# A change to a kernel

A Trainium2 kernel in raw Bass for eight cores. Each change is traced through the code before it is run; then its result is given, and at the end why.

## The inputs

From the reference program:

~~~python
D_MODEL = 1024
BATCH = 8
SEQ = 2048
DEPTH = 1
CHUNK = 64
D_PLE = 256
D_A = 512
H_A = 4
DK_A = D_A // H_A
DV_A = D_A // H_A
D_B = 512
H_B = 4
DK_B = (D_B // 2) // H_B
DV_B = D_B // H_B
GLA_RANK = 16
GLA_TAU = 16
NORM_EPS = 1e-6
IN_WIDTHS = (D_A, D_A, D_A, D_A,
             H_B * DK_B, H_B * DK_B, D_B, D_B,
             GLA_RANK,
             D_MODEL, D_MODEL)
D_IN = 4 * D_A + 2 * H_B * DK_B + 2 * D_B + GLA_RANK + 2 * D_MODEL
def setup_inputs(seed: int = 0) -> dict:
    key = jax.random.key(seed)
    ks = jax.random.split(key, 18)
    f32 = jnp.float32
    nrm = lambda k, shape, s: jax.random.normal(k, shape, f32) * s
    return {
        "x": nrm(ks[0], (BATCH, SEQ, D_MODEL), 1.0),
        "p": nrm(ks[1], (DEPTH, BATCH, SEQ, D_PLE), 1.0),
        "w_in": nrm(ks[2], (DEPTH, D_MODEL, D_IN), D_MODEL ** -0.5),
        "lb_logits": nrm(ks[3], (DEPTH + 1, D_A), 0.5),
        "w_gla_up": nrm(ks[4], (DEPTH, GLA_RANK, H_B * DK_B), GLA_RANK ** -0.5),
        "b_gla": nrm(ks[5], (DEPTH, H_B * DK_B), 0.1),
        "norm_pre": 1.0 + nrm(ks[6], (DEPTH, D_MODEL), 0.02),
        "norm_post": 1.0 + nrm(ks[7], (DEPTH, D_MODEL), 0.02),
        "head_norm_a": 1.0 + nrm(ks[8], (DEPTH, D_A), 0.02),
        "head_norm_b": 1.0 + nrm(ks[9], (DEPTH, D_B), 0.02),
        "w_branch_a": nrm(ks[10], (DEPTH, D_A, D_MODEL), D_A ** -0.5),
        "w_branch_b": nrm(ks[11], (DEPTH, D_B, D_MODEL), D_B ** -0.5),
        "w_out": nrm(ks[12], (DEPTH, D_MODEL, D_MODEL), D_MODEL ** -0.5),
        "w_ple": nrm(ks[13], (DEPTH, D_PLE, D_MODEL), D_PLE ** -0.5),
        "w_ple_gate": nrm(ks[14], (DEPTH, D_MODEL, D_MODEL), D_MODEL ** -0.5),
        "norm_ple": 1.0 + nrm(ks[15], (DEPTH, D_MODEL), 0.02),
    }
~~~

## The kernel

This version passes the check below. Parts that the changes do not touch are left out, as marked.

~~~python
import contextlib
import numpy as np
import concourse.bass as bass
import concourse.mybir as mybir
from concourse.alu_op_type import AluOpType as ALU
from concourse.bass_utils import run_bass_kernel_spmd
F32 = mybir.dt.float32
BF16 = mybir.dt.bfloat16
AF = mybir.ActivationFunctionType
T = 2048
D = 1024
NT = 16
NS = 4
DIN = 5648
EPS = 1e-6
class Arena:
    def __init__(self, nc, name, nbytes, ap=None):
        self.words = nbytes // 4
        if ap is None:
            self.t = nc.alloc_sbuf_tensor(name, [128, self.words], F32)
            self.ap = self.t.ap()
        else:
            self.ap = ap
        self.off = 0
        self.hi = 0
        self.last = (0, 0)
    def sub(self, rng):
        off, words = rng
        return Arena(None, None, words * 4, ap=self.ap[:, off:off + words])
    def mark(self):
        return self.off
    def reset(self, m):
        self.off = m
# ... lines 34 to 52 left out
def mm_acc(pe, out, pairs):
    n = len(pairs)
    for i, (l, r) in enumerate(pairs):
        ins = pe.matmul(out, lhsT=l, rhs=r, start=(i == 0), stop=(i == n - 1))
    return ins
def build_nc():
    nc = bass.Bass("TRN2", target_bir_lowering=False)
    def din(name, shape):
        return nc.dram_tensor(name, list(shape), F32, kind="ExternalInput").ap()
    x_d = din("x", [T, D])
    p_d = din("p", [T, 256])
    win_d = din("w_in", [D, DIN])
    wa_d = din("w_a", [512, D])
# ... lines 66 to 80 left out
    out_d = nc.dram_tensor("out", [T, D], F32, kind="ExternalOutput").ap()
# ... lines 82 to 87 left out
    with contextlib.ExitStack() as st:
        ar = Arena(nc, "arena", 206 * 1024)
        banks = [st.enter_context(nc.psum_tensor("bank%d" % i, [128, 512], F32)) for i in range(8)]
        def sem(name):
            return st.enter_context(nc.semaphore(name))
        def bankf(i):
            return banks[i][:]
        def bankb(i):
            return banks[i][:].bitcast(BF16)
# ... lines 97 to 131 left out
        st0 = [a0.alloc([4], F32) for _ in range(2)]
        tmp = [[ar.alloc([512], F32) for _ in range(6)] for _ in range(2)]
        qTs = [ar.alloc([4, 512], BF16) for _ in range(2)]
        kTs = [ar.alloc([4, 512], BF16) for _ in range(2)]
# ... lines 136 to 167 left out
        x1T = [ax.alloc([8, 128], BF16) for _ in range(2)]
        psb = [ax.alloc([256], F32) for _ in range(2)]
        pb = [ax.alloc([256], BF16) for _ in range(2)]
        pT = [ax.alloc([2, 128], BF16) for _ in range(2)]
        junkCs = [ao.alloc([512], BF16) for _ in range(4)]
# ... lines 173 to 183 left out
        d_xc = [sem("d_xc%d" % i) for i in range(2)]
        d_pc = [sem("d_pc%d" % i) for i in range(2)]
        d_out = [sem("d_out%d" % i) for i in range(2)]
        g_const, v_lbd, a_lbt, v_c, a_lnc, v_const = [
            sem(n) for n in ("g_const", "v_lbd", "a_lbt", "v_c", "a_lnc", "v_const")]
        a_xsq, a_xln, a_xrs, v_hb, p_htr, v_hT = [
            sem(n) for n in ("a_xsq", "a_xln", "a_xrs", "v_hb", "p_htr", "v_hT")]
        p_q, p_f, p_a16, p_z, a_aT, a_tq, a_tf, a_ln, a_E, a_N = [
            sem(n) for n in ("p_q", "p_f", "p_a16", "p_z", "a_aT", "a_tq", "a_tf", "a_ln", "a_E", "a_N")]
        v_sc, v_qg, v_ec, v_qT, v_kT, g_qz, g_kz = [
            sem(n) for n in ("v_sc", "v_qg", "v_ec", "v_qT", "v_kT", "g_qz", "g_kz")]
# ... lines 195 to 201 left out
        p_y, a_ysq, v_ys, v_ym, g_yr, v_yo, g_x1, a_x1b, p_xtr, a_x1T = [
            sem(n) for n in ("p_y", "a_ysq", "v_ys", "v_ym", "g_yr", "v_yo", "g_x1", "a_x1b", "p_xtr", "a_x1T")]
        g_pb, p_ptr, a_pT, p_e, a_esq, v_es, v_em, g_er, v_en, p_gt, a_gt, v_ge, v_out = [
            sem(n) for n in ("g_pb", "p_ptr", "a_pT", "p_e", "a_esq", "v_es", "v_em", "g_er", "v_en", "p_gt", "a_gt",
                             "v_ge", "v_out")]
        def blocks(S):
            return [4 * S + b for b in range(4)] if S < 4 else [16 + 2 * (S - 4) + b for b in range(2)]
        def block_of(j):
            return (j // 4, j % 4) if j < 16 else (4 + (j - 16) // 2, (j - 16) % 2)
        def ready(S):
            return blocks(S)[-1] + 1
        def prep_at(S, tt):
            if S + 1 < 4:
                return blocks(S + 1)[tt]
            if S + 1 < 8 and tt % 2 == 0:
                return blocks(S + 1)[tt // 2]
            return None
        def finished_at(S, tt):
            if S + 1 < 4:
                return blocks(S + 1)[tt - 1:tt + 1] if tt % 2 else []
            if S + 1 < 8:
                return [prep_at(S, tt)] if tt % 2 == 0 else []
            return []
        block = st.enter_context(nc.Block())
        @block.sync
        def _(sp):
            sp.dma_start(out=gpre_bc, in_=gpre_d.partition_broadcast(128).rearrange("p a b -> p (a b)")).then_inc(d_gpre, 16)
            sp.dma_start(out=xs[0], in_=x_d[0:128, :]).then_inc(d_x[0], 16)
            sp.dma_start(out=xs[1], in_=x_d[128:256, :]).then_inc(d_x[1], 16)
            sp.dma_start(out=xs[2], in_=x_d[256:384, :]).then_inc(d_x[2], 16)
            sp.dma_start(out=sm_lbl, in_=lbl_d).then_inc(d_lbl, 16)
            sp.dma_start(out=mask01, in_=mask01_d).then_inc(d_m01, 16)
            sp.dma_start(out=maskbd, in_=maskbd_d).then_inc(d_mbd, 16)
            sp.dma_start(out=hna, in_=hna_d).then_inc(d_hna, 16)
            sp.dma_start(out=hnb, in_=hnb_d).then_inc(d_hnb, 16)
            sp.dma_start(out=bgl, in_=bgl_d).then_inc(d_bgl, 16)
            for t in range(3, NT):
                sp.wait_ge(v_hb, t - 2)
                sp.dma_start(out=xs[t % 3], in_=x_d[t * 128:(t + 1) * 128, :]).then_inc(d_x[t % 3], 16)
            for k in range(8):
                if k >= 2:
                    if k % 2 == 0:
                        sp.wait_ge(g_wab, k // 2)
                    else:
                        sp.wait_ge(v_wab, k // 2)
                src = wa_v[:, k, :] if k < 4 else wb_v[:, k - 4, :]
                sp.dma_start(out=stage[k % 2], in_=src).then_inc(d_stg[k % 2], 16)
            sp.wait_ge(p_v, 32)
            sp.wait_ge(p_g, 32)
            sp.dma_start(out=gpost_bc, in_=gpost_d.partition_broadcast(128).rearrange("p a b -> p (a b)")).then_inc(d_gpost, 16)
            sp.wait_ge(v_on, 32)
            sp.wait_ge(g_on, 32)
            sp.wait_ge(g_Sb, 63)
            sp.wait_ge(a_oT, 32)
            sp.dma_start(out=gple_bc, in_=gple_d.partition_broadcast(128).rearrange("p a b -> p (a b)")).then_inc(d_gple, 16)
            sp.wait_ge(p_ob, 32)
            for t in range(NT):
                if t >= 2:
                    sp.wait_ge(v_out, 2 * (t - 1))
                    sp.dma_start(out=out_d[(t - 2) * 128:(t - 1) * 128, :], in_=yo[t % 2]).then_inc(d_out[t % 2], 16)
                    sp.wait_ge(g_pb, t - 1)
                sp.dma_start(out=xsC[t % 2], in_=x_d[t * 128:(t + 1) * 128, :]).then_inc(d_xc[t % 2], 16)
                sp.dma_start(out=psb[t % 2], in_=p_d[t * 128:(t + 1) * 128, :]).then_inc(d_pc[t % 2], 16)
            for t in range(NT - 2, NT):
                sp.wait_ge(v_out, 2 * (t + 1))
                sp.dma_start(out=out_d[t * 128:(t + 1) * 128, :], in_=yo[t % 2]).then_inc(d_out[t % 2], 16)
            sp.wait_ge(d_out[0], 16 * 8)
            sp.wait_ge(d_out[1], 16 * 8)
        @block.gpsimd
        def _(pool):
            pool.dma_start(out=ident, in_=ident_d).then_inc(d_ident, 16)
            pool.dma_start(out=wup[0:16, :], in_=wup_d).then_inc(d_wup, 16)
            pool.memset(epsc, EPS)
            pool.memset(onec, 1.0)
            pool.memset(nhalf, -0.5).then_inc(g_const, 1)
            for i in range(4):
                pool.dma_start(out=bufX[:, :, i * 512:(i + 1) * 512],
                               in_=win_v[:, :, i * 512:(i + 1) * 512]).then_inc(d_wA[i], 16)
            def pow_rstd(G):
                st4 = st4s[G % 2]
                pool.wait_ge(v_ms, G + 1)
                pool.tensor_tensor(out=st4[:, 8:12], in0=st4[:, 4:8], in1=nhalf[:, 0:4], op=ALU.pow).then_inc(g_pw, 1)
            def gate_o(G):
                pool.wait_ge(v_on, G + 1)
                pool.wait_ge(v_G, G + 1)
                if G >= 2:
                    pool.wait_ge(p_tro, G - 1)
                pool.tensor_tensor(out=onbs[G % 2], in0=on1.rearrange("p h c -> p (h c)"), in1=Gs[G % 2],
                                   op=ALU.mult).then_inc(g_on, 1)
            def state_out(S, tt, c):
                nblk = 4 if S < 4 else 2
                cg = 2 * (4 * S + tt) + c
                cl8 = 2 * tt + c
                pool.wait_ge(v_T, cg + 1)
                if cg >= 1:
                    pool.wait_ge(p_oi, cg)
                ebc = ecs[S % 3][:, 0:nblk, cl8:cl8 + 1].to_broadcast([128, nblk, 128])
                pool.tensor_tensor(out=Sbs[(cg + 1) % 2][:, 0:nblk, :], in0=Tts[cg % 2][:, 0:nblk, :], in1=ebc,
                                   op=ALU.mult).then_inc(g_Sb, 1)
            for S in range(8):
                for tt in range(4):
                    G = 4 * S + tt
                    if S == 1 and tt == 0:
                        pool.wait_ge(v_hT, NT)
                        for i, (c0_, w) in enumerate([(0, 512), (512, 512), (1024, 512), (1536, 16)]):
                            pool.dma_start(out=bufY[:, :, c0_:c0_ + w],
                                           in_=win_v[:, :, 2048 + c0_:2048 + c0_ + w]).then_inc(d_wB[i], 16)
                    if S == 3 and tt == 0:
                        pool.wait_ge(p_oi, 24)
                        pool.memset(qTs[0], 0.0).then_inc(g_qz, 1)
                    if S == 4 and tt == 0:
                        pool.wait_ge(p_oi, 32)
                        pool.memset(qTs[1], 0.0).then_inc(g_qz, 1)
                        pool.wait_ge(p_pst, 32)
                        for i in range(2):
                            pool.memset(kts[i], 0.0).then_inc(g_kz, 1)
                    if S == 5 and tt == 0:
                        for i in range(4):
                            pool.dma_start(out=bufX[:, :, i * 512:(i + 1) * 512],
# ... lines 321 to 328 left out
            gate_o(31)
            pool.wait_ge(v_const, 1)
            pool.wait_ge(p_v, 32)
            pool.wait_ge(p_g, 32)
            for k in range(0, 8, 2):
                pool.wait_ge(d_stg[0], 16 * (k // 2 + 1))
                sc = hna2[:, k:k + 1] if k < 4 else hnb2[:, k - 4:k - 3]
                pool.tensor_scalar(out=Wab[:, k, :], in0=stage[0], scalar1=sc, scalar2=0.0,
                                   op0=ALU.mult, op1=ALU.add).then_inc(g_wab, 1)
            def out_weights():
                for i in range(2):
                    pool.dma_start(out=Wout[:, :, i * 512:(i + 1) * 512],
                                   in_=wout_v[:, :, i * 512:(i + 1) * 512]).then_inc(d_wout[i], 16)
                pool.dma_start(out=Wple, in_=wple_v).then_inc(d_wple, 16)
            for u in range(32):
                s, fb = divmod(u, 8)
                if u == 0:
                    pool.wait_ge(p_tro, 32)
                    pool.wait_ge(p_pst, 64)
                    pool.wait_ge(v_on, 32)
                    pool.wait_ge(a_oT, 32)
                    out_weights()
                pool.wait_ge(v_ya, u + 1)
                pool.wait_ge(v_yb, u + 1)
                pool.tensor_tensor(out=ypT[:, fb, s * 512:(s + 1) * 512], in0=tas[u % 2], in1=tbs[u % 2],
                                   op=ALU.add).then_inc(g_yp, 1)
            pool.wait_ge(p_zb, 32)
            for i in range(2):
                pool.dma_start(out=Wg[:, :, i * 512:(i + 1) * 512],
                               in_=wg_v[:, :, i * 512:(i + 1) * 512]).then_inc(d_wg[i], 16)
            for t in range(NT):
                sl = t % 2
                sC = stC[sl]
                pool.wait_ge(d_pc[sl], 16 * (t // 2 + 1))
                if t >= 2:
                    pool.wait_ge(p_ptr, t - 1)
                pool.tensor_copy(out=pb[sl], in_=psb[sl]).then_inc(g_pb, 1)
                pool.wait_ge(v_ym, t + 1)
                pool.tensor_tensor(out=sC[:, 4:5], in0=sC[:, 3:4], in1=nhalf[:, 0:1], op=ALU.pow).then_inc(g_yr, 1)
                pool.wait_ge(v_em, t + 1)
                pool.tensor_tensor(out=sC[:, 12:13], in0=sC[:, 11:12], in1=nhalf[:, 0:1], op=ALU.pow).then_inc(g_er, 1)
                pool.wait_ge(v_yo, 2 * (t + 1))
                pool.wait_ge(d_xc[sl], 16 * (t // 2 + 1))
                pool.tensor_tensor(out=xsC[sl], in0=xsC[sl], in1=yo[sl], op=ALU.add).then_inc(g_x1, 1)
        @block.scalar
        def _(act):
            act.wait_ge(v_lbd, 1)
            act.activation(out=lbt, in_=lbd, func=AF.Tanh, scale=0.5).then_inc(a_lbt, 1)
            act.wait_ge(v_c, 1)
            act.activation(out=lnc1, in_=c1, func=AF.Ln).then_inc(a_lnc, 1)
            act.wait_ge(g_const, 1)
            for t in range(NT):
                s0 = st0[t % 2]
                act.wait_ge(d_x[t % 3], 16 * (t // 3 + 1))
                if t >= 1:
                    act.wait_ge(a_xsq, t)
                if t >= 2:
                    act.wait_ge(v_hb, t - 1)
                act.activation(out=junk0, in_=xs[t % 3], func=AF.Square, accum_out=s0[:, 0:1]).then_inc(a_xsq, 1)
                act.wait_ge(a_xsq, t + 1)
                act.activation(out=s0[:, 1:2], in_=s0[:, 0:1], func=AF.Ln, scale=1.0 / D,
                               bias=epsc[:, 0:1]).then_inc(a_xln, 1)
                act.wait_ge(a_xln, t + 1)
                act.activation(out=s0[:, 2:3], in_=s0[:, 1:2], func=AF.Exp, scale=-0.5).then_inc(a_xrs, 1)
            def gates_tanh(j):
                t1, t2 = tmp[j % 2][0:2]
                act.wait_ge(p_q, j + 1)
                if j >= 2:
                    act.wait_ge(v_qT, j - 1)
                    act.wait_ge(v_kT, j - 1)
                act.activation(out=t1, in_=bankf(0), func=AF.Tanh, scale=0.5).then_inc(a_tq, 1)
                act.wait_ge(p_f, j + 1)
                act.activation(out=t2, in_=bankf(1), func=AF.Tanh, scale=0.5).then_inc(a_tf, 1)
            def log_f(j):
                t2, t3 = tmp[j % 2][1:3]
                b = block_of(j)[1]
                act.wait_ge(a_tf, j + 1)
                if j >= 2:
                    act.wait_ge(v_sc, j - 1)
                act.wait_ge(v_c, 1)
                act.activation(out=t3, in_=t2, func=AF.Ln, scale=c1[:, b:b + 1], bias=c0[:, b:b + 1]).then_inc(a_ln, 1)
            def copy_aT(S):
                act.wait_ge(p_a16, S - 3)
                act.activation(out=aTs[S % 2][0:16, :], in_=bankf(4)[0:16, :], func=AF.Copy).then_inc(a_aT, 1)
            def gate_exp(j):
                t1 = tmp[j % 2][0]
                b = block_of(j)[1]
                act.wait_ge(p_z, j - 15)
                act.wait_ge(v_qT, j - 1)
                act.wait_ge(v_const, 1)
                act.activation(out=t1, in_=bankf(4), func=AF.Exp, scale=-1.0, bias=nbgl[:, b:b + 1]).then_inc(a_tf, 1)
            def log_alpha(j):
                t1, t3 = tmp[j % 2][0], tmp[j % 2][2]
                act.wait_ge(a_tf, j + 1)
                act.wait_ge(v_sc, j - 1)
                act.activation(out=t3, in_=t1, func=AF.Ln, bias=onec[:, 0:1]).then_inc(a_ln, 1)
            def decays(j):
                t4, Ebt, Enb = tmp[j % 2][3:6]
                b = block_of(j)[1]
                act.wait_ge(v_sc, j + 1)
                if j >= 2:
                    act.wait_ge(v_qT, j - 1)
                    act.wait_ge(v_kT, j - 1)
                if j < 16:
                    act.activation(out=Ebt, in_=t4, func=AF.Exp).then_inc(a_E, 1)
                    act.activation(out=Enb, in_=t4, func=AF.Exp, scale=-1.0, bias=lnc1[:, b:b + 1]).then_inc(a_N, 1)
                else:
                    act.activation(out=Ebt, in_=t4, func=AF.Exp, scale=-1.0 / 16).then_inc(a_E, 1)
                    act.activation(out=Enb, in_=t4, func=AF.Exp, scale=1.0 / 16).then_inc(a_N, 1)
            def copy_v(G):
                act.wait_ge(p_v, G + 1)
                if G >= 2:
                    act.wait_ge(p_pst, 2 * (G - 1))
                act.activation(out=vbfs[G % 2], in_=bankf(2), func=AF.Copy).then_inc(a_v, 1)
            def tanh_g(G):
                act.wait_ge(p_g, G + 1)
                if G >= 2:
                    act.wait_ge(v_G, G - 1)
                act.activation(out=tgs[G % 2], in_=bankf(2), func=AF.Tanh, scale=0.5).then_inc(a_tg, 1)
            def copy_kt(S, G):
                kt = kts[G % 2]
                nblk = 4 if S < 4 else 2
                tpk = bankb(3)[:, 0:nblk * 128].rearrange("p (b c) -> p b c", b=nblk)
                act.wait_ge(p_trk, G + 1)
                if G >= 2:
                    act.wait_ge(p_pst, 2 * (G - 1))
                if S < 4:
                    act.activation(out=kt, in_=tpk, func=AF.Copy).then_inc(a_kt, 1)
                else:
                    act.wait_ge(g_kz, 2)
                    ktv = kt.rearrange("p (b h) c -> p b h c", h=2)
                    act.activation(out=ktv[:, :, 0, 0:64], in_=tpk[:, :, 0:64], func=AF.Copy)
                    act.activation(out=ktv[:, :, 1, 64:128], in_=tpk[:, :, 64:128], func=AF.Copy).then_inc(a_kt, 1)
            def squares_o(G):
                op_ = bankf(5).rearrange("p (h c) -> p h c", h=4)
                st4 = st4s[G % 2]
                act.wait_ge(p_oi, 2 * G + 2)
                if G >= 1:
                    act.wait_ge(a_sq, G)
                if G >= 2:
                    act.wait_ge(v_ms, G - 1)
                for h in range(4):
                    ins = act.activation(out=junk4[:, h, :], in_=op_[:, h, :], func=AF.Square,
                                         accum_out=st4[:, h:h + 1])
                ins.then_inc(a_sq, 1)
            def copy_oT(G):
                oT = oTa if G < 16 else oTb
                tl = slice((G % 16) * 128, (G % 16 + 1) * 128)
                tpo = bankb(7)[:, 512:1024].rearrange("p (b c) -> p b c", b=4)
                act.wait_ge(p_tro, G + 1)
                act.activation(out=oT[:, :, tl], in_=tpo, func=AF.Copy).then_inc(a_oT, 1)
            act.wait_ge(a_lnc, 1)
            for j0 in (0, 2):
                gates_tanh(j0)
                gates_tanh(j0 + 1)
                log_f(j0)
                log_f(j0 + 1)
                decays(j0)
                decays(j0 + 1)
            for S in range(8):
                for tt in range(4):
                    G = 4 * S + tt
                    j = prep_at(S, tt)
                    if S >= 3 and S < 7 and tt == 0:
                        copy_aT(S + 1)
                    if G > 0:
                        squares_o(G - 1)
                    copy_v(G)
                    copy_kt(S, G)
                    if j is not None and j < 16:
                        gates_tanh(j)
                    if j is not None and j >= 16:
                        gate_exp(j)
                    tanh_g(G)
                    for i in finished_at(S, tt):
                        if i < 16:
                            log_f(i)
                        else:
                            log_alpha(i)
                    for i in finished_at(S, tt):
                        decays(i)
                    if G > 0:
                        copy_oT(G - 1)
            squares_o(31)
            copy_oT(31)
            act.wait_ge(g_on, 32)
            act.wait_ge(p_tro, 32)
            for u in range(32):
                b0 = 4 * (u % 2)
                act.wait_ge(p_za, u + 1)
                if u >= 2:
                    act.wait_ge(g_yp, u - 1)
                act.activation(out=tas[u % 2], in_=bankf(b0), func=AF.Sigmoid).then_inc(a_za, 1)
                act.wait_ge(p_zb, u + 1)
                act.activation(out=tbs[u % 2], in_=bankf(b0 + 1), func=AF.Sigmoid).then_inc(a_zb, 1)
            def cast_x1(t):
                act.wait_ge(g_x1, t + 1)
                if t >= 2:
                    act.wait_ge(p_xtr, t - 1)
                act.activation(out=x1b[t % 2], in_=xsC[t % 2], func=AF.Copy).then_inc(a_x1b, 1)
            def gate_rows(t):
                act.wait_ge(p_xtr, t + 1)
                if t >= 2:
                    act.wait_ge(p_gt, 2 * (t - 1))
                act.activation(out=x1T[t % 2], in_=bankb(7).rearrange("p (k c) -> p k c", k=8),
                               func=AF.Copy).then_inc(a_x1T, 1)
                for hf in range(2):
                    act.wait_ge(p_gt, 2 * t + hf + 1)
                    if t >= 2:
                        act.wait_ge(v_ge, 2 * (t - 2) + hf + 1)
                    act.activation(out=tgC[t % 2][:, hf * 512:(hf + 1) * 512], in_=bankf(hf),
                                   func=AF.Sigmoid).then_inc(a_gt, 1)
            for t in range(NT):
                sl = t % 2
                sC = stC[sl]
                if t > 0:
                    cast_x1(t - 1)
                for hf in range(2):
# ... lines 547 to 549 left out
                    if t >= 2:
                        act.wait_ge(v_ys, t - 1)
                    act.activation(out=junkCs[hf], in_=bankf(4 + hf), func=AF.Square,
                                   accum_out=sC[:, hf:hf + 1]).then_inc(a_ysq, 1)
                act.wait_ge(p_ptr, t + 1)
                if t >= 2:
                    act.wait_ge(p_e, 2 * (t - 1))
                act.activation(out=pT[sl], in_=bankb(6)[:, 0:256].rearrange("p (k c) -> p k c", k=2),
                               func=AF.Copy).then_inc(a_pT, 1)
                for hf in range(2):
                    act.wait_ge(p_e, 2 * t + hf + 1)
                    if t >= 1:
                        act.wait_ge(a_esq, 2 * t - 1 + hf)
                    if t >= 2:
                        act.wait_ge(v_es, t - 1)
                    act.activation(out=junkCs[2 + hf], in_=bankf(2 + hf), func=AF.Square,
                                   accum_out=sC[:, 8 + hf:9 + hf]).then_inc(a_esq, 1)
                if t > 0:
                    gate_rows(t - 1)
            cast_x1(NT - 1)
            gate_rows(NT - 1)
        @block.vector
        def _(dve):
            dve.wait_ge(d_lbl, 16)
            dve.tensor_tensor(out=lbd, in0=sm_lbl[:, 0:4], in1=sm_lbl[:, 4:8], op=ALU.subtract).then_inc(v_lbd, 1)
            dve.wait_ge(a_lbt, 1)
            dve.tensor_scalar(out=c0, in0=lbt, scalar1=0.25, scalar2=0.75, op0=ALU.mult, op1=ALU.add)
            dve.tensor_scalar(out=c1, in0=lbt, scalar1=-0.25, scalar2=0.25, op0=ALU.mult,
                              op1=ALU.add).then_inc(v_c, 1)
            dve.wait_ge(d_bgl, 16)
            dve.tensor_scalar(out=nbgl, in0=bgl, scalar1=-1.0, scalar2=None, op0=ALU.mult)
            dve.wait_ge(d_hna, 16)
            dve.tensor_scalar(out=hna2, in0=hna, scalar1=0.5, scalar2=None, op0=ALU.mult)
            dve.wait_ge(d_hnb, 16)
            dve.tensor_scalar(out=hnb2, in0=hnb, scalar1=0.5, scalar2=None, op0=ALU.mult).then_inc(v_const, 1)
            def copy_hT(t):
                dve.wait_ge(p_htr, t + 1)
                dve.tensor_copy(out=hT[:, :, t * 128:(t + 1) * 128],
                                in_=bankb(6 + t % 2).rearrange("p (k c) -> p k c", k=8)).then_inc(v_hT, 1)
            dve.wait_ge(d_gpre, 16)
            for t in range(NT):
                dve.wait_ge(a_xrs, t + 1)
                if t >= 2:
                    dve.wait_ge(p_htr, t - 1)
                dve.scalar_tensor_tensor(out=hb[t % 2], in0=xs[t % 3], scalar=st0[t % 2][:, 2:3], in1=gpre_bc,
                                         op0=ALU.mult, op1=ALU.mult).then_inc(v_hb, 1)
                if t >= 1:
                    copy_hT(t - 1)
            copy_hT(NT - 1)
            def silu_q(j):
                t1 = tmp[j % 2][0]
                dve.wait_ge(a_tq, j + 1)
                dve.scalar_tensor_tensor(out=t1, in0=t1, scalar=1.0, in1=bankf(0), op0=ALU.add,
                                         op1=ALU.mult).then_inc(v_qg, 1)
            def scan(j):
                t3, t4 = tmp[j % 2][2:4]
                dve.wait_ge(a_ln, j + 1)
                if j >= 2:
                    dve.wait_ge(a_N, j - 1)
                dve.tensor_tensor_scan(out=t4, data0=mask01, data1=t3, initial=0.0, op0=ALU.mult,
                                       op1=ALU.add).then_inc(v_sc, 1)
            def q_and_k(j):
                S, b = block_of(j)
                t1, t2, t3, t4, Ebt, Enb = tmp[j % 2]
                qT, kT = qTs[S % 2], kTs[S % 2]
                dve.wait_ge(a_E, j + 1)
# ... lines 616 to 622 left out
                if j < 16:
                    dve.wait_ge(v_qg, j + 1)
                    dve.scalar_tensor_tensor(out=qT[:, b, :], in0=t1, scalar=-0.5 * 128 ** -0.5, in1=Ebt,
                                             op0=ALU.mult, op1=ALU.mult).then_inc(v_qT, 1)
                    dve.wait_ge(a_N, j + 1)
                    dve.scalar_tensor_tensor(out=kT[:, b, :], in0=t2, scalar=-1.0, in1=Enb, op0=ALU.add,
                                             op1=ALU.mult).then_inc(v_kT, 1)
                else:
                    dve.wait_ge(p_q, j + 1)
                    dve.wait_ge(g_qz, min(S - 3, 2))
                    dve.scalar_tensor_tensor(out=qT[0:64, 2 * b, :], in0=bankf(0)[0:64, :], scalar=64 ** -0.5,
                                             in1=Ebt[0:64, :], op0=ALU.mult, op1=ALU.mult)
                    dve.scalar_tensor_tensor(out=qT[64:128, 2 * b + 1, :], in0=bankf(0)[64:128, :],
                                             scalar=64 ** -0.5, in1=Ebt[64:128, :], op0=ALU.mult,
                                             op1=ALU.mult).then_inc(v_qT, 1)
                    dve.wait_ge(p_f, j + 1)
                    dve.wait_ge(a_N, j + 1)
                    dve.tensor_tensor(out=kT[:, b, :], in0=bankf(1), in1=Enb, op=ALU.mult).then_inc(v_kT, 1)
            def mask_scores(G):
                scp = bankf(4).rearrange("p (h c) -> p h c", h=4)
                dve.wait_ge(p_sc, G + 1)
                if G >= 2:
                    dve.wait_ge(p_oi, 2 * (G - 1))
                dve.tensor_tensor(out=smks[G % 2], in0=scp, in1=maskbd.unsqueeze(1).to_broadcast([128, 4, 128]),
                                  op=ALU.mult).then_inc(v_smk, 1)
            def silu_g(G):
                dve.wait_ge(a_tg, G + 1)
                if G >= 2:
                    dve.wait_ge(g_on, G - 1)
                dve.scalar_tensor_tensor(out=Gs[G % 2], in0=tgs[G % 2], scalar=1.0, in1=bankf(2), op0=ALU.add,
                                         op1=ALU.mult).then_inc(v_G, 1)
            def state(S, tt, c):
                nblk = 4 if S < 4 else 2
# ... lines 656 to 670 left out
                for b in range(nblk):
                    ins = dve.scalar_tensor_tensor(out=Tts[cg % 2][:, b, :], in0=Tts[(cg + 1) % 2][:, b, :],
                                                   scalar=ecp[:, b, pcol:pcol + 1], in1=pp[:, b, :], op0=ALU.mult,
                                                   op1=ALU.add)
                ins.then_inc(v_T, 1)
            def mean_sq(G):
                st4 = st4s[G % 2]
                dve.wait_ge(a_sq, G + 1)
                if G >= 2:
                    dve.wait_ge(v_on, G - 1)
                dve.tensor_scalar(out=st4[:, 4:8], in0=st4[:, 0:4], scalar1=1.0 / 128, scalar2=EPS, op0=ALU.mult,
                                  op1=ALU.add).then_inc(v_ms, 1)
            def norm_o(G):
                st4 = st4s[G % 2]
                dve.wait_ge(g_pw, G + 1)
                if G >= 1:
                    dve.wait_ge(g_on, G)
                dve.tensor_tensor(out=on1, in0=bankf(5).rearrange("p (h c) -> p h c", h=4),
                                  in1=st4[:, 8:12].unsqueeze(2).to_broadcast([128, 4, 128]),
                                  op=ALU.mult).then_inc(v_on, 1)
            dve.wait_ge(d_m01, 16)
            dve.wait_ge(d_mbd, 16)
            for j0 in (0, 2):
                silu_q(j0)
                silu_q(j0 + 1)
                scan(j0)
                scan(j0 + 1)
                q_and_k(j0)
                q_and_k(j0 + 1)
            for S in range(8):
                for tt in range(4):
                    G = 4 * S + tt
# ... lines 703 to 706 left out
                    if G > 0:
                        norm_o(G - 1)
                    if j is not None and j < 16:
                        silu_q(j)
                    silu_g(G)
# ... lines 712 to 722 left out
            for k in range(1, 8, 2):
                dve.wait_ge(d_stg[1], 16 * (k // 2 + 1))
                sc = hna2[:, k:k + 1] if k < 4 else hnb2[:, k - 4:k - 3]
                dve.tensor_scalar(out=Wab[:, k, :], in0=stage[1], scalar1=sc, scalar2=None,
                                  op0=ALU.mult).then_inc(v_wab, 1)
            for u in range(32):
                b0 = 4 * (u % 2)
                dve.wait_ge(a_za, u + 1)
                dve.wait_ge(p_oa, u + 1)
                dve.tensor_tensor(out=tas[u % 2], in0=tas[u % 2], in1=bankf(b0 + 2), op=ALU.mult).then_inc(v_ya, 1)
                dve.wait_ge(a_zb, u + 1)
                dve.wait_ge(p_ob, u + 1)
                dve.tensor_tensor(out=tbs[u % 2], in0=tbs[u % 2], in1=bankf(b0 + 3), op=ALU.mult).then_inc(v_yb, 1)
            def gated_rows(t):
                sl = t % 2
                for hf in range(2):
                    hs = slice(hf * 512, (hf + 1) * 512)
                    dve.wait_ge(a_gt, 2 * t + hf + 1)
                    dve.wait_ge(v_en, 2 * t + hf + 1)
                    dve.tensor_tensor(out=en[sl][:, hs], in0=tgC[sl][:, hs], in1=en[sl][:, hs],
                                      op=ALU.mult).then_inc(v_ge, 1)
                    dve.wait_ge(v_ge, 2 * t + hf + 1)
                    dve.wait_ge(g_x1, t + 1)
                    dve.tensor_tensor(out=yo[sl][:, hs], in0=en[sl][:, hs], in1=xsC[sl][:, hs],
                                      op=ALU.add).then_inc(v_out, 1)
            dve.wait_ge(d_gpost, 16)
            dve.wait_ge(d_gple, 16)
            dve.wait_ge(p_ob, 32)
            for t in range(NT):
                sl = t % 2
                sC = stC[sl]
                dve.wait_ge(a_ysq, 2 * (t + 1))
                dve.tensor_tensor(out=sC[:, 2:3], in0=sC[:, 0:1], in1=sC[:, 1:2], op=ALU.add).then_inc(v_ys, 1)
                dve.wait_ge(v_ys, t + 1)
                dve.tensor_scalar(out=sC[:, 3:4], in0=sC[:, 2:3], scalar1=1.0 / D, scalar2=EPS, op0=ALU.mult,
                                  op1=ALU.add).then_inc(v_ym, 1)
                dve.wait_ge(a_esq, 2 * (t + 1))
                dve.tensor_tensor(out=sC[:, 10:11], in0=sC[:, 8:9], in1=sC[:, 9:10], op=ALU.add).then_inc(v_es, 1)
                dve.wait_ge(v_es, t + 1)
                dve.tensor_scalar(out=sC[:, 11:12], in0=sC[:, 10:11], scalar1=1.0 / D, scalar2=EPS, op0=ALU.mult,
                                  op1=ALU.add).then_inc(v_em, 1)
                for hf in range(2):
                    hs = slice(hf * 512, (hf + 1) * 512)
                    dve.wait_ge(g_yr, t + 1)
                    if t >= 2:
                        dve.wait_ge(d_out[sl], 16 * (t // 2))
                    dve.scalar_tensor_tensor(out=yo[sl][:, hs], in0=bankf(4 + hf), scalar=sC[:, 4:5],
                                             in1=gpost_bc[:, hs], op0=ALU.mult, op1=ALU.mult).then_inc(v_yo, 1)
                for hf in range(2):
                    hs = slice(hf * 512, (hf + 1) * 512)
                    dve.wait_ge(g_er, t + 1)
                    if t >= 2:
                        dve.wait_ge(v_out, 2 * (t - 2) + hf + 1)
                    dve.scalar_tensor_tensor(out=en[sl][:, hs], in0=bankf(2 + hf), scalar=sC[:, 12:13],
                                             in1=gple_bc[:, hs], op0=ALU.mult, op1=ALU.mult).then_inc(v_en, 1)
                if t > 0:
                    gated_rows(t - 1)
            gated_rows(NT - 1)
        @block.tensor
        def _(pe):
            pe.wait_ge(d_ident, 16)
            for t in range(NT):
                tpb = bankb(6 + t % 2).rearrange("p (k c) -> p k c", k=8)
                pe.wait_ge(v_hb, t + 1)
                if t >= 2:
                    pe.wait_ge(v_hT, t - 1)
                for k in range(8):
                    ins = pe.transpose(out=tpb[:, k, :], in_=hb[t % 2][:, k * 128:(k + 1) * 128], identity=ident)
                ins.then_inc(p_htr, 1)
            def cols(S):
                return (0, 512, 1024, 1536, bufX) if S < 4 else (0, 256, 512, 1024, bufY)
            def q_proj(j):
                S, b = block_of(j)
                c, W = cols(S)[0] + b * 128, cols(S)[4]
                tok = slice((S % 4) * 512, (S % 4 + 1) * 512)
                if j < 16:
                    pe.wait_ge(v_hT, 4 * (S + 1))
                    pe.wait_ge(d_wA[0], 16)
                    if j >= 1:
# ... lines 802 to 807 left out
            def f_proj(j):
# ... lines 809 to 815 left out
                else:
                    pe.wait_ge(d_wB[0], 16)
                    pe.wait_ge(a_tf, 16)
                    pe.wait_ge(v_kT, j)
                mm_acc(pe, bankf(1), [(W[:, k, c:c + 128], hT[:, k, tok]) for k in range(8)]).then_inc(p_f, 1)
            def a16_proj(S):
                tok = slice((S % 4) * 512, (S % 4 + 1) * 512)
                pe.wait_ge(d_wB[3], 16)
                pe.wait_ge(v_smk, 4 * (S - 1))
                mm_acc(pe, bankf(4)[0:16, :], [(bufY[:, k, 1536:1552], hT[:, k, tok])
                                               for k in range(8)]).then_inc(p_a16, 1)
            def z_proj(j):
                S, b = block_of(j)
                pe.wait_ge(a_aT, S - 3)
                pe.wait_ge(d_wup, 16)
                if b == 0:
                    pe.wait_ge(v_smk, 4 * (S - 1) + 1)
                else:
                    pe.wait_ge(v_smk, 4 * (S - 1) + 3)
                pe.matmul(bankf(4), lhsT=wup[0:16, b * 128:(b + 1) * 128], rhs=aTs[S % 2][0:16, :], start=True,
                          stop=True).then_inc(p_z, 1)
            def v_proj(S, G):
                c, W = cols(S)[2], cols(S)[4]
                tl = slice((G % 16) * 128, (G % 16 + 1) * 128)
                pe.wait_ge(d_wA[2] if S < 4 else d_wB[1], 16)
                if G >= 1:
                    pe.wait_ge(v_G, G)
                mm_acc(pe, bankf(2), [(hT[:, k, tl], W[:, k, c:c + 512]) for k in range(8)]).then_inc(p_v, 1)
            def g_proj(S, G):
                c, W = cols(S)[3], cols(S)[4]
                tl = slice((G % 16) * 128, (G % 16 + 1) * 128)
                pe.wait_ge(d_wA[3] if S < 4 else d_wB[2], 16)
                pe.wait_ge(a_v, G + 1)
                mm_acc(pe, bankf(2), [(hT[:, k, tl], W[:, k, c:c + 512]) for k in range(8)]).then_inc(p_g, 1)
            def k_rows(S, tt):
                G = 4 * S + tt
                nblk = 4 if S < 4 else 2
                tl = slice(tt * 128, (tt + 1) * 128)
                tpk = bankb(3)[:, 0:nblk * 128].rearrange("p (b c) -> p b c", b=nblk)
                pe.wait_ge(v_kT, ready(S))
                if G >= 1:
                    pe.wait_ge(a_kt, G)
                for b in range(nblk):
                    ins = pe.transpose(out=tpk[:, b, :], in_=kTs[S % 2][:, b, tl], identity=ident)
                ins.then_inc(p_trk, 1)
            def scores(S, tt):
                G = 4 * S + tt
# ... lines 863 to 875 left out
            def o_intra(S, tt):
                G = 4 * S + tt
                op_ = bankf(5).rearrange("p (h c) -> p h c", h=4)
                pe.wait_ge(v_smk, G + 1)
                pe.wait_ge(a_v, G + 1)
                if G >= 1:
                    pe.wait_ge(v_on, G)
                for h in range(4):
                    ins = pe.matmul(op_[:, h, :], lhsT=smks[G % 2][:, h, :], rhs=vbfs[G % 2][:, h * 128:(h + 1) * 128],
                                    start=(h == 0), stop=False, skip_group_check=True)
                if G % 16 == 0:
                    ins.then_inc(p_oi, 1)
            def o_inter(S, tt, c):
                G = 4 * S + tt
# ... lines 890 to 896 left out
                for h in range(4):
                    b = h if S < 4 else h // 2
                    ins = pe.matmul(op_[pr, h, :], lhsT=qTs[S % 2][:, h, cl], rhs=Sbs[cg % 2][:, b, :], start=False,
                                    stop=(c == 1 and h == 3), skip_group_check=True)
                ins.then_inc(p_oi, 1)
            def state(S, tt, c):
                G = 4 * S + tt
# ... lines 904 to 915 left out
            def o_cols(G):
                tpo = bankb(7)[:, 512:1024].rearrange("p (b c) -> p b c", b=4)
                pe.wait_ge(g_on, G + 1)
                if G >= 1:
                    pe.wait_ge(a_oT, G)
                for h in range(4):
                    ins = pe.transpose(out=tpo[:, h, :], in_=onbs[G % 2][:, h * 128:(h + 1) * 128], identity=ident)
                ins.then_inc(p_tro, 1)
            def a16_before(S, tt):
                return min(S - 2, 4)
            def gate_logits_before(S, tt):
                return 2 * (S - 3) + (tt + 1) // 2 if S < 7 else 8
# ... lines 928 to 930 left out
            for S in range(8):
                for tt in range(4):
                    G = 4 * S + tt
                    j = prep_at(S, tt)
                    if S >= 3 and S < 7 and tt == 0:
                        a16_proj(S + 1)
                    v_proj(S, G)
                    k_rows(S, tt)
                    scores(S, tt)
                    if j is not None:
                        q_proj(j)
                        if j >= 16:
# ... lines 943 to 946 left out
                    state(S, tt, 0)
                    if j is not None:
                        f_proj(j)
                    if G > 0:
# ... lines 951 to 954 left out
            for u in range(32):
# ... lines 956 to 959 left out
                if u == 0:
                    pe.wait_ge(a_tq, 16)
                if u == 1:
                    pe.wait_ge(v_smk, 32)
# ... lines 964 to 987 left out
            def gate_proj(t):
                sl = t % 2
                tpx = bankb(7).rearrange("p (k c) -> p k c", k=8)
                pe.wait_ge(a_x1b, t + 1)
                if t >= 1:
                    pe.wait_ge(a_x1T, t)
                for k in range(8):
                    ins = pe.transpose(out=tpx[:, k, :], in_=x1b[sl][:, k * 128:(k + 1) * 128], identity=ident)
                ins.then_inc(p_xtr, 1)
                for hf in range(2):
# ... lines 998 to 1005 left out
            for t in range(NT):
# ... lines 1007 to 1014 left out
                tpp = bankb(6)[:, 0:256].rearrange("p (k c) -> p k c", k=2)
                pe.wait_ge(g_pb, t + 1)
                if t >= 1:
                    pe.wait_ge(a_pT, t)
                for k in range(2):
                    ins = pe.transpose(out=tpp[:, k, :], in_=pb[sl][:, k * 128:(k + 1) * 128], identity=ident)
                ins.then_inc(p_ptr, 1)
                for hf in range(2):
                    pe.wait_ge(a_pT, t + 1)
# ... lines 1024 to 1032 left out
def _consts():
    ident = np.eye(128, dtype=np.float32)
    j = np.arange(128)[:, None]
    i = np.arange(128)[None, :]
    maskbd = ((j <= i) & ((j // 64) == (i // 64))).astype(np.float32)
    m01 = np.ones((128, 512), np.float32)
    m01[:, ::64] = 0.0
    return ident, maskbd, m01
# ... lines 1041 to 1073 left out
_NC_CACHE = {}
def kernel(x, p, w_in, lb_logits, w_gla_up, b_gla, norm_pre, norm_post, head_norm_a, head_norm_b,
           w_branch_a, w_branch_b, w_out, w_ple, w_ple_gate, norm_ple):
    in_maps = make_in_maps(x, p, w_in, lb_logits, w_gla_up, b_gla, norm_pre, norm_post, head_norm_a, head_norm_b,
                           w_branch_a, w_branch_b, w_out, w_ple, w_ple_gate, norm_ple)
    if "nc" not in _NC_CACHE:
        _NC_CACHE["nc"] = build_nc()
    nc = _NC_CACHE["nc"]
    res = run_bass_kernel_spmd(nc, in_maps, core_ids=list(range(8)))
    out = np.stack([np.asarray(r["out"]) for r in res.results], axis=0).astype(np.float32)
    return out
~~~

## The check

Each version is built for the chip and then run in the instruction-level simulator with its race detector on. The run must end, and the outputs must be finite and agree with the reference within bounds. A version can fail by a data race, a semaphore race, a deadlock, NaN or inf, wrong values, a read of memory that it has not written, or a refusal by the build. The simulator fills memory that was never written with NaN and refuses most reads of bytes that still belong to an earlier tile.

## Change 1, to the kernel above

~~~diff
--- before.py
+++ after.py
@@ -257,11 +257,12 @@
             sp.wait_ge(p_ob, 32)
             for t in range(NT):
                 if t >= 2:
+                    sp.wait_ge(g_pb, t - 1)
+                sp.dma_start(out=psb[t % 2], in_=p_d[t * 128:(t + 1) * 128, :]).then_inc(d_pc[t % 2], 16)
+                if t >= 2:
                     sp.wait_ge(v_out, 2 * (t - 1))
                     sp.dma_start(out=out_d[(t - 2) * 128:(t - 1) * 128, :], in_=yo[t % 2]).then_inc(d_out[t % 2], 16)
-                    sp.wait_ge(g_pb, t - 1)
                 sp.dma_start(out=xsC[t % 2], in_=x_d[t * 128:(t + 1) * 128, :]).then_inc(d_xc[t % 2], 16)
-                sp.dma_start(out=psb[t % 2], in_=p_d[t * 128:(t + 1) * 128, :]).then_inc(d_pc[t % 2], 16)
             for t in range(NT - 2, NT):
                 sp.wait_ge(v_out, 2 * (t + 1))
                 sp.dma_start(out=out_d[t * 128:(t + 1) * 128, :], in_=yo[t % 2]).then_inc(d_out[t % 2], 16)
@@ -356,15 +357,19 @@
             for i in range(2):
                 pool.dma_start(out=Wg[:, :, i * 512:(i + 1) * 512],
                                in_=wg_v[:, :, i * 512:(i + 1) * 512]).then_inc(d_wg[i], 16)
+            def cast_p(t):
+                pool.wait_ge(d_pc[t % 2], 16 * (t // 2 + 1))
+                if t >= 2:
+                    pool.wait_ge(p_ptr, t - 1)
+                pool.tensor_copy(out=pb[t % 2], in_=psb[t % 2]).then_inc(g_pb, 1)
+            cast_p(0)
             for t in range(NT):
                 sl = t % 2
                 sC = stC[sl]
-                pool.wait_ge(d_pc[sl], 16 * (t // 2 + 1))
-                if t >= 2:
-                    pool.wait_ge(p_ptr, t - 1)
-                pool.tensor_copy(out=pb[sl], in_=psb[sl]).then_inc(g_pb, 1)
                 pool.wait_ge(v_ym, t + 1)
                 pool.tensor_tensor(out=sC[:, 4:5], in0=sC[:, 3:4], in1=nhalf[:, 0:1], op=ALU.pow).then_inc(g_yr, 1)
+                if t + 1 < NT:
+                    cast_p(t + 1)
                 pool.wait_ge(v_em, t + 1)
                 pool.tensor_tensor(out=sC[:, 12:13], in0=sC[:, 11:12], in1=nhalf[:, 0:1], op=ALU.pow).then_inc(g_er, 1)
                 pool.wait_ge(v_yo, 2 * (t + 1))
@@ -390,14 +395,17 @@
                                bias=epsc[:, 0:1]).then_inc(a_xln, 1)
                 act.wait_ge(a_xln, t + 1)
                 act.activation(out=s0[:, 2:3], in_=s0[:, 1:2], func=AF.Exp, scale=-0.5).then_inc(a_xrs, 1)
-            def gates_tanh(j):
-                t1, t2 = tmp[j % 2][0:2]
+            def tanh_q(j):
+                t1 = tmp[j % 2][0]
                 act.wait_ge(p_q, j + 1)
                 if j >= 2:
                     act.wait_ge(v_qT, j - 1)
+                act.activation(out=t1, in_=bankf(0), func=AF.Tanh, scale=0.5).then_inc(a_tq, 1)
+            def tanh_f(j):
+                t2 = tmp[j % 2][1]
+                act.wait_ge(p_f, j + 1)
+                if j >= 2:
                     act.wait_ge(v_kT, j - 1)
-                act.activation(out=t1, in_=bankf(0), func=AF.Tanh, scale=0.5).then_inc(a_tq, 1)
-                act.wait_ge(p_f, j + 1)
                 act.activation(out=t2, in_=bankf(1), func=AF.Tanh, scale=0.5).then_inc(a_tf, 1)
             def log_f(j):
                 t2, t3 = tmp[j % 2][1:3]
@@ -479,8 +487,10 @@
                 act.activation(out=oT[:, :, tl], in_=tpo, func=AF.Copy).then_inc(a_oT, 1)
             act.wait_ge(a_lnc, 1)
             for j0 in (0, 2):
-                gates_tanh(j0)
-                gates_tanh(j0 + 1)
+                tanh_q(j0)
+                tanh_f(j0)
+                tanh_q(j0 + 1)
+                tanh_f(j0 + 1)
                 log_f(j0)
                 log_f(j0 + 1)
                 decays(j0)
@@ -496,10 +506,12 @@
                     copy_v(G)
                     copy_kt(S, G)
                     if j is not None and j < 16:
-                        gates_tanh(j)
+                        tanh_q(j)
                     if j is not None and j >= 16:
                         gate_exp(j)
                     tanh_g(G)
+                    if j is not None and j < 16:
+                        tanh_f(j)
                     for i in finished_at(S, tt):
                         if i < 16:
                             log_f(i)
@@ -756,11 +768,6 @@
                 dve.wait_ge(v_ys, t + 1)
                 dve.tensor_scalar(out=sC[:, 3:4], in0=sC[:, 2:3], scalar1=1.0 / D, scalar2=EPS, op0=ALU.mult,
                                   op1=ALU.add).then_inc(v_ym, 1)
-                dve.wait_ge(a_esq, 2 * (t + 1))
-                dve.tensor_tensor(out=sC[:, 10:11], in0=sC[:, 8:9], in1=sC[:, 9:10], op=ALU.add).then_inc(v_es, 1)
-                dve.wait_ge(v_es, t + 1)
-                dve.tensor_scalar(out=sC[:, 11:12], in0=sC[:, 10:11], scalar1=1.0 / D, scalar2=EPS, op0=ALU.mult,
-                                  op1=ALU.add).then_inc(v_em, 1)
                 for hf in range(2):
                     hs = slice(hf * 512, (hf + 1) * 512)
                     dve.wait_ge(g_yr, t + 1)
@@ -768,6 +775,11 @@
                         dve.wait_ge(d_out[sl], 16 * (t // 2))
                     dve.scalar_tensor_tensor(out=yo[sl][:, hs], in0=bankf(4 + hf), scalar=sC[:, 4:5],
                                              in1=gpost_bc[:, hs], op0=ALU.mult, op1=ALU.mult).then_inc(v_yo, 1)
+                dve.wait_ge(a_esq, 2 * (t + 1))
+                dve.tensor_tensor(out=sC[:, 10:11], in0=sC[:, 8:9], in1=sC[:, 9:10], op=ALU.add).then_inc(v_es, 1)
+                dve.wait_ge(v_es, t + 1)
+                dve.tensor_scalar(out=sC[:, 11:12], in0=sC[:, 10:11], scalar1=1.0 / D, scalar2=EPS, op0=ALU.mult,
+                                  op1=ALU.add).then_inc(v_em, 1)
                 for hf in range(2):
                     hs = slice(hf * 512, (hf + 1) * 512)
                     dve.wait_ge(g_er, t + 1)
~~~

### Trace

1. The diff, hunk by hunk.
 - sync, phase C loop: the `psb[t % 2]` load and its `g_pb >= t-1` wait move ahead of the `v_out` wait and the `out_d` store (`d_pc`, `d_out`, `d_xc`).
 - gpsimd, phase C: the cast into `pb` becomes `cast_p`. Tile 0 is cast before the loop, tile t+1 after the `g_yr` pow of trip t.
 - scalar: `gates_tanh` splits into `tanh_q` (bank 0, `tmp[..][0]`, `a_tq`, `v_qT`) and `tanh_f` (bank 1, `tmp[..][1]`, `a_tf`, `v_kT`).
 - scalar prologue: both halves are called in the old order.
 - scalar main loop: `tanh_f(j)` moves behind `tanh_g(G)`.
 - vector, phase C (two hunks, one move): the `v_es`/`v_em` pair moves behind the two `yo` writes.

2. sync: is `psb` overwritten before it is cast? At t=2 the wait is `g_pb >= 1`, which is the cast of tile 0, the previous holder of slot 0. At t=15 it is `g_pb >= 14`, the cast of tile 13, slot 1. The cast of t-2 itself waited for the slot's earlier load, so two loads never share `d_pc[slot]` in flight.

3. sync: `xsC[t%2]` is still loaded after both `g_pb` and `v_out >= 2(t-1)`. That `v_out` comes from `gated_rows(t-2)`, which waited for `g_x1 >= t-1` and, through `a_gt`, came behind the gate path fed by `cast_x1(t-2)`. Every reader of the slot is finished. The store still sits behind its `v_out`.

4. gpsimd: counts in `cast_p`. `cast_p(0)` waits `d_pc[0] >= 16`; `cast_p(1)` waits `d_pc[1] >= 16`; `cast_p(2)` waits `d_pc[0] >= 32` and `p_ptr >= 1`; `cast_p(15)`, in trip 14, waits `d_pc[1] >= 128` and `p_ptr >= 14`. Slot 1 was last read by the transposes of tile 13, the fourteenth `p_ptr`. Sixteen casts give `g_pb` = 16, as before; no cast runs in trip 15.

5. gpsimd: can `cast_p(t+1)` close a cycle, since it now stands before `g_er` and `g_x1` of t? It needs the `psb` load of t+1. Before issuing that load, sync must pass trip t's `v_out >= 2(t-1)`, from `gated_rows(t-2)`, which vector runs at the end of trip t-1. Gpsimd already passed `v_ym >= t+1`, which vector raises in trip t, later. Sync's next wait, `g_pb >= t`, is the cast of tile t-1, done. At t=1 sync has no `v_out` wait in trip 1 and needs `g_pb >= 1` in trip 2. The `p_ptr >= t` half is tensor's trip t-1: `a_esq >= 2t`, passed by vector in trip t-1, depends on `a_pT`, hence on that `p_ptr`. No cycle.

6. What did the later `g_pb` formerly imply? `g_pb >= t+1` used to stand behind `g_x1` of tile t-1, hence `v_yo >= 2t` and `v_em >= t`. Tensor waits on it before the bank 6 transposes, then computes e(t) into banks 2 and 3. Those banks need vector's `en` reads of tile t-1, which the old `g_pb` did not imply either: `en` comes after `v_yo` and gpsimd never waits `v_en`. So that protection has to be in the omitted lines, independent of this move. For banks 4 and 5, y(t) is issued before this trip's `g_pb` wait, and the previous wait, `g_pb >= t`, implied only `v_yo >= 2(t-1)`, one tile short. Bank 6 itself is covered by the printed `a_pT >= t`.

7. Is `pb[1]` now written too early over older bytes? It was behind `g_x1` of tile 0; it is now behind `v_ym >= 1` and `d_pc[1]`, whose load followed `p_ob >= 32` on sync. `pb[0]`, allocated in the same list, is written with fewer phase C waits and always was. The alloc lines that fix the exact overlap are left out. Nothing printed shows a late owner of `pb[1]` alone.

8. scalar: `tanh_q` loses the `v_kT` wait. It writes only `tmp[j%2][0]`. For j<16 the readers are `silu_q` and the `qT` product; `v_qT >= j-1` covers tile j-2 in that slot. `kT` reads `t2` and `Enb`, not `t1`. `tanh_f` writes `t2`, whose readers are `log_f` and the `kT` product, and it keeps `v_kT >= j-1`. At j=4: `v_qT >= 3` and `v_kT >= 3`, block 2's products. Both tight and sufficient.

9. scalar: order in the main loop. In S=0, tt=0, j=4: `tanh_q(4)`, `tanh_g(0)`, `tanh_f(4)`. `finished_at(0,1)` is [4,5], and `log_f(5)` follows `tanh_f(5)` of the same trip; it waits `a_tf >= 6`, the sixth increment. At S=2, tt=3, `tanh_f(15)` is increment 16, before `gate_exp(16)`, so tensor's `a_tf >= 16` keeps its meaning.

10. Can `tanh_g` before `tanh_f` block? `tanh_g` waits `p_g` and `v_G >= G-1`. `g_proj` prints waits on weights and `a_v >= G+1`, raised earlier by `copy_v(G)`. Its call site and the start of `f_proj` are left out. If `g_proj` precedes `f_proj`, the new order matches tensor's; if it follows, nothing printed on tensor awaits `tanh_f(j)` in between. Vector's `silu_q(j)` then `silu_g(G)` need `a_tq` and `a_tg`, in scalar's order. No cycle in printed lines.

11. vector: `yo` now precedes `v_em`. It waits `g_yr >= t+1`, which gpsimd raises straight after `v_ym >= t+1`, with no wait on `v_em` or the cast. `d_out[sl] >= 16*(t//2)` is the store of t-2, which sync issues in trip t after `g_pb >= t-1` (cast in trip t-3 of gpsimd, or before the loop) and `gated_rows(t-2)`. Both precede. Scalar has finished banks 4 and 5, since `v_ym` followed `a_ysq >= 2(t+1)`.

12. vector: slots of `sC`. Gpsimd rewrites column 4 at t after its own `v_yo >= 2(t-1)` at t-2. Column 12 is rewritten after `v_em >= t+1`, behind `gated_rows(t-2)` and its `v_en` waits. Column 11 is rewritten by vector after `g_er >= t-1`. `en` still waits `g_er`, hence `a_esq`, so banks 2 and 3 are free of scalar. The fresh `v_es` wait still separates columns 10 and 11.

13. `yo[sl]` reuse: the reader of t-2 on gpsimd is covered by `g_x1` inside `gated_rows(t-2)`, the store by `d_out`. Operands, dtypes and engines are unchanged, and no buffer grows.

14. Weighing: no fault was found. The riskiest new access is the early `pb[(t+1)%2]` write, closed by `pool.wait_ge(p_ptr, t - 1)` evaluated at t+1. Remaining doubt lies in omitted waits on tensor and the arena overlap. The forecast is a pass.

Verdict before the run: it passes the check (chance of passing: 92 in 100).

### Result

The version passed the check. It also gave the right result on a Trainium2 chip.

## Why change 1 passed

A near version deadlocked:

~~~text
DeadlockException: Deadlock detected!
simulate(): machine quiescent with 5 timeline(s) still parked — deadlock:
  Core 0: DVE waits for PL, PL waits for SP, SP waits for DVE.
  Core 0: DVE is stuck at I-4018 (EventSemaphore, just before kernel.py:787): g_er (Sem216) is 1 and must be >= 2. PL I-724 (TensorTensor, kernel.py:373) would add 1, but comes 4 instructions after I-720, where PL is stuck; 14 more instructions would add to it.
  Core 0: PL is stuck at I-720 (EventSemaphore, just before kernel.py:363): d_pc0 (Sem135) is 16 and must be >= 32. SP I-113 (DMACopy, kernel.py:264) would add 16, but comes 4 instructions after I-109, where SP is stuck; 6 more instructions would add to it.
[cut]
~~~

From that version to this one:

~~~diff
--- before.py
+++ after.py
@@ -258,9 +258,10 @@
             for t in range(NT):
                 if t >= 2:
+                    sp.wait_ge(g_pb, t - 1)
+                sp.dma_start(out=psb[t % 2], in_=p_d[t * 128:(t + 1) * 128, :]).then_inc(d_pc[t % 2], 16)
+                if t >= 2:
                     sp.wait_ge(v_out, 2 * (t - 1))
                     sp.dma_start(out=out_d[(t - 2) * 128:(t - 1) * 128, :], in_=yo[t % 2]).then_inc(d_out[t % 2], 16)
-                    sp.wait_ge(g_pb, t - 1)
                 sp.dma_start(out=xsC[t % 2], in_=x_d[t * 128:(t + 1) * 128, :]).then_inc(d_xc[t % 2], 16)
-                sp.dma_start(out=psb[t % 2], in_=p_d[t * 128:(t + 1) * 128, :]).then_inc(d_pc[t % 2], 16)
             for t in range(NT - 2, NT):
                 sp.wait_ge(v_out, 2 * (t + 1))
~~~

The delicate place is the cast moved ahead. `cast_p(t + 1)` now stands on gpsimd between the `g_yr` and `g_er` increments of trip t, so the `psb` load of tile t+1 must not depend on anything vector does after its `g_er` wait of trip t.

The near version had the load behind `sp.wait_ge(v_out, 2 * (t - 1))`. In trip 2 that wait needs `gated_rows(0)`, which vector runs at the end of trip 1, after the `en` writes that wait `g_er >= 2`. The message shows that ring. DVE is stuck with `g_er` 1 and needing 2. PL is stuck at I-720 with `d_pc0` 16 and needing 32, four instructions before the I-724 that would raise `g_er`. SP is stuck at I-109, four before the load I-113. SP's own line is cut off, but counting back (load, `xsC` load, `g_pb` wait, store, `v_out` wait) puts I-109 at the `v_out` wait, and the ring line agrees: SP waits for DVE, which raises `v_out`, while `g_pb` is raised by PL.

Within its trip, this version issues the load after only `sp.wait_ge(g_pb, t - 1)`. In trip 2 that is `g_pb >= 1`, which `cast_p(0)` gives before the loop. For tile t+1 the latest earlier `v_out` wait is that of sync trip t, met by `gated_rows(t-2)` in vector trip t-1. The rule comes from the code: a wait may not need work that its own queue's later increments release.

The trace in hindsight. Step 5 decided it: it followed the load of tile t+1 back through sync and found only the `v_out >= 2(t-1)` of trip t before it, then the `g_pb >= t` already met. That is the ring the near version closes. Step 14 put the greatest risk in the `pb` write rather than in this ring.



Step 6 rested on left-out lines for where y(t) is issued and for the bank guards, step 7 on the unseen alloc lines, and step 10 on the unseen call site of `g_proj` and the start of `f_proj`. The passing run shows no hang or race there in the simulator; the separate chip result was right.

To carry over. When a cast is moved ahead of an increment that another engine needs, follow the load that feeds it through every earlier wait on its issuing queue, and check that none of them needs work behind that increment.
